# A change to a kernel

A Trainium2 kernel in Tile. Each change is traced through the code before it is run; then its result is given, and at the end why.

## The inputs

From the reference program:

~~~python
D_MODEL = 1024
BATCH = 1
SEQ = 256
DEPTH = 2
N_EVEN = (DEPTH + 1) // 2
N_ODD = DEPTH // 2
POOL_WINDOWS = (2, 4, 8, 16)
POOL_GROUPS = len(POOL_WINDOWS)
POOL_GROUP_DIM = D_MODEL // POOL_GROUPS
SSM_EXPAND = 2
SSM_D_INNER = SSM_EXPAND * D_MODEL
SSM_HEAD_DIM = 64
SSM_N_HEADS = SSM_D_INNER // SSM_HEAD_DIM
SSM_N_GROUPS = 8
SSM_HEADS_PER_GROUP = SSM_N_HEADS // SSM_N_GROUPS
SSM_D_STATE = 128
SSM_CONV = 4
SSM_CHUNK = 128
SSM_BC_DIM = SSM_N_GROUPS * SSM_D_STATE
SSM_CONV_DIM = SSM_D_INNER + 2 * SSM_BC_DIM
SSM_IN_DIM = SSM_D_INNER + SSM_CONV_DIM + SSM_N_HEADS
D_FF_DENSE = 2816
N_EXPERTS = 8
TOP_K = 2
D_FF_EXPERT = 3584
NORM_EPS = 1e-6
SSM_NORM_EPS = 1e-5
DT_MIN = 1e-3
DT_MAX = 1e-1
kernel_name = "hybrid_pool_ssd_moe_trunk"
_drawn_inputs = setup_inputs
def setup_inputs(seed: int = 0) -> dict:
    key = jax.random.key(seed)
    ks = jax.random.split(key, 32)
    f32 = jnp.float32
    def nrm(k, shape, fan_in):
        return jax.random.normal(k, shape, f32) * (fan_in ** -0.5)
    def gain(k, shape):
        return 1.0 + 0.1 * jax.random.normal(k, shape, f32)
    dt0 = jnp.exp(jax.random.uniform(ks[14], (N_ODD, SSM_N_HEADS), f32)
                  * (np.log(DT_MAX) - np.log(DT_MIN)) + np.log(DT_MIN))
    dt_bias = dt0 + jnp.log(-jnp.expm1(-dt0))
    return {
        "x": jax.random.normal(ks[0], (BATCH, SEQ, D_MODEL), f32),
        "pool_norm_w": gain(ks[1], (N_EVEN, D_MODEL)),
        "pool_w": nrm(ks[2], (N_EVEN, POOL_GROUPS, POOL_GROUP_DIM, POOL_GROUP_DIM), POOL_GROUP_DIM),
        "pool_scale": 0.5 + 0.05 * jax.random.normal(ks[3], (N_EVEN, D_MODEL), f32),
        "dense_norm_w": gain(ks[4], (N_EVEN, D_MODEL)),
        "dense_w_gate": nrm(ks[5], (N_EVEN, D_MODEL, D_FF_DENSE), D_MODEL),
        "dense_w_up": nrm(ks[6], (N_EVEN, D_MODEL, D_FF_DENSE), D_MODEL),
        "dense_w_down": nrm(ks[7], (N_EVEN, D_FF_DENSE, D_MODEL), D_FF_DENSE),
        "ssd_norm_w": gain(ks[8], (N_ODD, D_MODEL)),
        "ssd_w_in": nrm(ks[9], (N_ODD, D_MODEL, SSM_IN_DIM), D_MODEL),
        "ssd_conv_w": 0.5 * jax.random.normal(ks[10], (N_ODD, SSM_CONV, SSM_CONV_DIM), f32),
        "ssd_conv_b": 0.02 * jax.random.normal(ks[11], (N_ODD, SSM_CONV_DIM), f32),
        "ssd_dt_bias": dt_bias,
        "ssd_a_log": jnp.log(jax.random.uniform(ks[12], (N_ODD, SSM_N_HEADS), f32, 1.0, 16.0)),
        "ssd_d": gain(ks[13], (N_ODD, SSM_N_HEADS)),
        "ssd_gate_norm_w": gain(ks[15], (N_ODD, SSM_D_INNER)),
        "ssd_w_out": nrm(ks[16], (N_ODD, SSM_D_INNER, D_MODEL), SSM_D_INNER),
        "moe_norm_w": gain(ks[17], (N_ODD, D_MODEL)),
        "moe_w_router": nrm(ks[18], (N_ODD, D_MODEL, N_EXPERTS), D_MODEL),
        "moe_w_gate": nrm(ks[19], (N_ODD, N_EXPERTS, D_MODEL, D_FF_EXPERT), D_MODEL),
        "moe_w_up": nrm(ks[20], (N_ODD, N_EXPERTS, D_MODEL, D_FF_EXPERT), D_MODEL),
        "moe_w_down": nrm(ks[21], (N_ODD, N_EXPERTS, D_FF_EXPERT, D_MODEL), D_FF_EXPERT),
        "final_norm_w": gain(ks[22], (D_MODEL,)),
    }
def setup_inputs(seed=0):
    import zlib
    import numpy as np
    out = dict(_drawn_inputs(seed))
    spreads = {}
    factors = {}
    for name, (base, spread) in spreads.items():
        noise = np.random.default_rng([zlib.crc32(name.encode()), seed]).standard_normal(out[name].shape)
        drawn = base * np.exp(spread * noise) if base else spread * noise
        out[name] = __import__('jax').numpy.asarray(drawn.astype(out[name].dtype))
    for name, factor in factors.items():
        out[name] = (out[name] * factor).astype(out[name].dtype)
    return out
~~~

## The kernel

This version passes the check below. Parts that the changes do not touch are left out, as marked.

~~~python
from contextlib import ExitStack
import concourse.bass as bass
import concourse.tile as tile
from concourse import mybir
from concourse._compat import with_exitstack
F32 = mybir.dt.float32
F32R = mybir.dt.float32r
BF16 = mybir.dt.bfloat16
I32 = mybir.dt.int32
AF = mybir.ActivationFunctionType
ALU = mybir.AluOpType
AX = mybir.AxisListType
P = 128
D = 1024
T = 256
WINDOWS = (2, 4, 8, 16)
NFD = 11
NPAIR = 4
NE = 8
NFB = 7
NEG = -1e30
C_PN, C_GN, C_CB, C_CW, C_DTB, C_AL, C_MN, C_RT = 0, 8, 24, 56, 184, 185, 186, 194
C_ID = 258
C_IOTA, C_INV, C_TRI8 = C_ID + 128, C_ID + 256, C_ID + 320
NCOL = C_ID + 384
# ... lines 26 to 32 stand in the diff
class Stream:
    def __init__(self, nc, unit, chunks):
        self.nc, self.chunks = nc, chunks
        self.pools, self.of, self.cur, self.total, self.clock = [], {}, [], 0, 0
        self.add_pool(unit, NU)
        self.nd = self.ns = self.nu = 0
        self.raw, self.parts = {}, {}
        self.used = self.live = self.reserve = 0
        self.look = 2
        self.pool_every = 0
    def add_pool(self, pool, n):
        self.pools.append((pool, [0] * n))
        self.total += n
    def get(self, shape, dt=F32):
# ... lines 47 to 49 left out
        times.pop(0)
        t = pool.tile(shape, dt, tag="u", name="u")
        self.of[id(t)] = (t, times)
        return t
    def put(self, *tiles):
        for t in tiles:
            self.clock += 1
            self.of.pop(id(t))[1].append(self.clock)
            self.used -= 1
    def pump(self, to=1 << 30):
        while self.nd < min(len(self.chunks), to):
            if self.total - self.used <= max(0, self.look + 1 - self.live) + 1 + self.reserve:
                break
            src, scale = self.chunks[self.nd]
            t = self.get([P, src.shape[-1]])
# ... lines 65 to 67 left out
    def ahead(self, to):
        while self.ns < min(to, len(self.chunks)):
            i = self.ns
            src, scale = self.chunks[i]
            n = src.shape[-1]
            if i not in self.raw:
                self.pump(i + 1)
            raw = self.raw.pop(i)
            hi, lo = self.get([P, n], F32R), self.get([P, n], F32R)
            for p, s in enumerate(range(0, n, D)):
                c = slice(s, s + D)
                if scale is None:
                    self.nc.scalar.activation(hi[:, c], raw[:, c], AF.Copy)
                    on_pool = p == 1 and self.pool_every and i % self.pool_every == 0
                    eng = self.nc.gpsimd if on_pool else self.nc.vector
                    eng.tensor_sub(lo[:, c], raw[:, c], hi.bitcast(F32)[:, c])
                else:
                    w = scale[s // D]
                    self.nc.scalar.activation(hi[:, c], raw[:, c], AF.Copy, scale=w)
# ... lines 87 to 93 left out
    def next(self, k, look=None):
        self.ahead(self.nu + 1 + (self.look if look is None else look))
        hi, lo = self.parts.pop(self.nu)
        self.cur.append((hi, lo))
        self.nu += 1
        return (hi.rearrange("p (k f) -> p k f", k=k), lo.rearrange("p (k f) -> p k f", k=k))
    def done(self, n=1):
        for _ in range(n):
            self.put(*self.cur.pop(0))
        self.live -= n
        self.pump()
@with_exitstack
def trunk_kernel(ctx, tc, x, cols, bands, cbf, rows, dskip, poolw, dgate, dup, ddown, wdt, wxbc, wz, wout,
                 mgate, mup, mdown, out, stop=None):
    nc = tc.nc
    cst = ctx.enter_context(tc.tile_pool(name="cst", bufs=1))
    unit = ctx.enter_context(tc.tile_pool(name="unit", bufs=NU))
    qp = ctx.enter_context(tc.tile_pool(name="qp", bufs=NQ))
    sm = ctx.enter_context(tc.tile_pool(name="sm", bufs=1))
    psA = ctx.enter_context(tc.tile_pool(name="psA", bufs=4, space=bass.MemoryType.PSUM))
    psB = ctx.enter_context(tc.tile_pool(name="psB", bufs=4, space=bass.MemoryType.PSUM))
    ctx.enter_context(tc.manual_schedule())
    mm, act, dve, pool = nc.tensor.matmul, nc.scalar.activation, nc.vector, nc.gpsimd
    def pa(shape=(P, 512), dt=F32):
        return psA.tile(list(shape), dt, tag="a", name="a")
    def pb(shape=(P, 512), dt=F32):
        return psB.tile(list(shape), dt, tag="b", name="b")
    def q(shape=(P, 512), dt=F32):
        return qp.tile(list(shape), dt, tag="q", name="q")
    small_n = [0]
    def small(shape, dt=F32, bufs=1):
        small_n[0] += 1
        return sm.tile(list(shape), dt, name=f"s{small_n[0]}")
    xs = cst.tile([P, 2, D], F32, name="xs")
    col = cst.tile([P, NCOL], F32, name="col")
    cb = cst.tile([P, NBF], BF16, name="cb")
    rowp = ctx.enter_context(tc.tile_pool(name="rowp", bufs=1))
    def row(i, eng=None, pool=None):
        t = (pool or rowp).tile([P, D], F32, tag="row", name="row")
        (eng or nc.scalar).dma_start(t, bass.AP(tensor=rows.tensor, offset=rows.offset + i * D,
                                                ap=[[0, P], [1, D]]))
        return t
    core_scope = ctx.enter_context(ExitStack())
    padp = core_scope.enter_context(tc.tile_pool(name="padp", bufs=1))
    qap = core_scope.enter_context(tc.tile_pool(name="qap", bufs=NQA))
    def qa(shape=(P, 512), dt=F32):
        return qap.tile(list(shape), dt, tag="qa", name="qa")
    xv = x.rearrange("(t p) d -> p t d", p=P)
    for t in range(2):
        nc.sync.dma_start(xs[:, t], xv[:, t])
    dsk = cst.tile([P, 32], F32, name="dsk")
    chunks = [(poolw, None)]
    order = []
    for f in range(NFD):
        order += [dgate[f], dup[f]]
        if f:
            order.append(ddown[f - 1])
    order.append(ddown[NFD - 1])
    for j in range(NPAIR):
        order += [wz[2 * j], wz[2 * j + 1]] + [wdt] * (j == 0)
        order += [wxbc[8 + j], wxbc[12 + j], wxbc[2 * j], wxbc[2 * j + 1]]
    chunks += [(a, None) for a in order]
    for o in range(8):
        chunks.append((wout[o], [col[:, C_GN + 2 * o + e:C_GN + 2 * o + e + 1] for e in range(2)]))
    nbs = NE * NFB
    def gu(src, b):
        return [(src[b // NFB, b % NFB, h], None) for h in range(2)]
    chunks += gu(mgate, 0) + gu(mup, 0)
    for b in range(nbs):
# ... lines 163 to 168 stand in the diff
    iota1 = col[:, C_IOTA:C_IOTA + P]
    eps6 = cst.tile([P, 1], F32, name="eps6")
    eps5 = cst.tile([P, 1], F32, name="eps5")
    dve.memset(eps6, 1e-6)
    dve.memset(eps5, 1e-5)
    def table(f):
        act(small([P, 1]), eps6, f)
    def mean_square(src, junk, parts, h, on_act=True):
        c = slice(h * 512, (h + 1) * 512)
        if on_act:
            act(junk[:, c], src[:, c], AF.Square, accum_out=parts[:, h:h + 1])
        else:
            dve.scalar_tensor_tensor(junk[:, c], src[:, c], 1.0, src[:, c], op0=ALU.mult, op1=ALU.mult,
                                     accum_out=parts[:, h:h + 1])
    def rstd(parts):
        s1, rs = small([P, 1]), small([P, 1])
        dve.tensor_add(s1, parts[:, 0:1], parts[:, 1:2])
        act(s1, s1, AF.Sqrt, scale=1.0 / D, bias=eps6)
        dve.reciprocal(rs, s1)
        return rs
    def hilo(hi, lo, src):
        act(hi, src, AF.Copy)
        dve.tensor_sub(lo, src, hi.bitcast(F32))
    def norm(t, w, junk, add):
        parts = small([P, 2])
        for h in range(2):
            add(t, h)
            mean_square(xs[:, t], junk, parts, h)
        rs = rstd(parts)
        for h in range(2):
            c = slice(h * 512, (h + 1) * 512)
            dve.scalar_tensor_tensor(junk[:, c], xs[:, t, c], rs, w[:, c], op0=ALU.mult, op1=ALU.mult)
    def norm_T(t, junk, th, tl):
        for kk in range(2):
            ps = pb((P, 4, P))
            for k in range(4):
                nc.tensor.transpose(ps[:, k], junk[:, (4 * kk + k) * P:(4 * kk + k + 1) * P], ident)
            d = (slice(None), slice(4 * kk, 4 * kk + 4), slice(t * P, (t + 1) * P))
            hilo(th[d], tl[d], ps)
    def wst(ps, wh, wl, f, xh, xl, ks):
        n = len(ks)
        for i, k in enumerate(ks):
            c = slice(f * P, (f + 1) * P)
# ... lines 212 to 214 left out
    def rows_mm(acc, lh, ll, wh, wl, start, stop):
        for h in range(2):
            c = slice(h * 512, (h + 1) * 512)
            mm(acc[h], lh, wh[:, c], start=start, stop=False)
            mm(acc[h], lh, wl[:, c], start=False, stop=False)
        for h in range(2):
            c = slice(h * 512, (h + 1) * 512)
            mm(acc[h], ll, wh[:, c], start=False, stop=stop)
# ... lines 223 to 225 left out
    st.look, st.pool_every = 4, 1
# ... lines 227 to 237 left out
    hh, hl = U([P, 2, D], F32R), U([P, 2, D], F32R)
# ... lines 239 to 255 left out
    act(s1, s1, AF.Sqrt, scale=1.0 / D, bias=eps6)
# ... lines 257 to 287 left out
    acc = [[pa(), pa()] for t in range(2)]
# ... lines 289 to 297 left out
    def add_pool(t, h):
        s = slice(h * 512, (h + 1) * 512)
        y = q()
        dve.tensor_mul(y, acc[t][h], w_scale[:, s])
        dve.tensor_add(xs[:, t, s], xs[:, t, s], y)
# ... lines 303 to 319 left out
        ps = pb((P, 2, 256))
# ... lines 321 to 343 left out
    acc = [[pa(), pa()] for t in range(2)]
    def down(f, parts, w=None, ts=(0, 1)):
        dh, dl = w or st.next(2)
# ... lines 347 to 354 left out
    st.look, st.pool_every = 2, 0
    for f in range(NFD):
# ... lines 357 to 360 left out
        hh, hl = q((P, 2, T), F32R), q((P, 2, T), F32R)
# ... lines 362 to 388 left out
    st.reserve = 2
    last = [st.next(2, 2), st.next(2, 2)]
    for i in range(2):
        down(NFD - 2 + i, parts[NFD - 2 + i], last[i], (0,))
    if stop == "dense":
        for i in range(2):
            down(NFD - 2 + i, parts[NFD - 2 + i], last[i], (1,))
# ... lines 396 to 398 left out
        return finish(xs)
    norm(0, w_ssd, xn[:, 0], add_acc)
    down(NFD - 2, parts[NFD - 2], last[0], (1,))
    norm_T(0, xn[:, 0], thz, tlz)
    down(NFD - 1, parts[NFD - 1], last[1], (1,))
    st.done(2)
    norm(1, w_ssd, xn[:, 1], add_acc)
    st.reserve, st.look = 2, 2
    th, tl = thz, tlz
    nega = cst.tile([P, 1], F32, name="nega")
    nc.scalar.dma_start(dsk, bass.AP(tensor=dskip.tensor, offset=dskip.offset, ap=[[0, P], [1, 32]]))
    acs3 = padp.tile([96, T], BF16, name="acs3")
    tmaj = padp.tile([P, 2, P], F32, name="tmaj")
    def dt_part():
        wh, wl = st.next(8)
        dps = pb((P, T))
        wst(dps, wh, wl, 0, th, tl, range(8))
        st.done()
        act(nega, col[:, C_AL:C_AL + 1], AF.Exp)
        pool.tensor_scalar(nega, nega, -1.0, None, op0=ALU.mult)
        v, e, r, s, s2, pz, relu, acs, stk = [qa((P, T)) for _ in range(9)]
        dve.tensor_scalar(v, dps, col[:, C_DTB:C_DTB + 1], None, op0=ALU.add)
        act(e, v, AF.Abs)
        act(e, e, AF.Exp, scale=-1.0)
        act(relu, v, AF.Relu)
        odd = (17, 15, 13, 11, 9, 7, 5, 3)
        kc = small([P, 8])
        for i, k in enumerate(odd):
            pool.memset(kc[:, i:i + 1], 1.0 / k)
        pool.tensor_scalar(r, e, 2.0, None, op0=ALU.add)
        yield
        dve.reciprocal(r, r)
        pool.tensor_mul(s, e, r)
        pool.tensor_mul(s2, s, s)
        pool.tensor_mul(pz, s2, kc[:, 0:1].to_broadcast([P, T]))
        for i in range(1, 8):
            pool.tensor_add(pz, pz, kc[:, i:i + 1].to_broadcast([P, T]))
            pool.tensor_mul(pz, pz, s2)
        pool.tensor_mul(pz, pz, s)
        pool.tensor_add(pz, pz, s)
        pool.tensor_add(pz, pz, pz)
        dt = v
        pool.tensor_add(dt, pz, relu)
        da, one = e, r
        pool.tensor_mul(da, dt, nega.to_broadcast([P, T]))
        pool.memset(one, 1.0)
        yield
        yield
# ... lines 447 to 452 stand in the diff
        for c in range(2):
            l = slice(c * P, (c + 1) * P)
            act(stk[64:96, l], acs[64:96, l], AF.Exp, scale=-1.0, bias=acs[64:96, c * P + 127:c * P + 128])
# ... lines 456 to 479 stand in the diff
    npad = [0]
    def xbc_chunk(ct0):
        wh, wl = st.next(8)
        ps = pb((P, 2, T))
        for c in range(2):
            wst(ps[:, c], wh, wl, c, th, tl, range(8))
        st.done()
        pad = pads[npad[0] % 2]
        npad[0] += 1
        act(pad[:, :, 4:], ps, AF.Copy)
        r = q((P, 2, T))
        w = [[col[:, C_CW + 4 * (ct0 + c) + k:C_CW + 4 * (ct0 + c) + k + 1] for k in range(4)] for c in range(2)]
        bias = [col[:, C_CB + ct0 + c:C_CB + ct0 + c + 1] for c in range(2)]
        act(r[:, 0], ps[:, 0], AF.Identity, scale=w[0][3], bias=bias[0])
        dve.tensor_scalar(r[:, 1], pad[:, 1, 4:], w[1][3], bias[1], op0=ALU.mult, op1=ALU.add)
        for k in range(3):
            for c in range(2):
                dve.scalar_tensor_tensor(r[:, c], pad[:, c, 1 + k:1 + k + T], w[c][k], r[:, c],
                                         op0=ALU.mult, op1=ALU.add)
        return r
    def z_tile(zps, t, i, wh, wl):
        l = slice(t * P, (t + 1) * P)
        for k in range(4):
            a, b = th[:, 4 * i + k, l], tl[:, 4 * i + k, l]
            mm(zps[t], a, wh[:, k], start=i == 0 and k == 0, stop=False)
            mm(zps[t], a, wl[:, k], start=False, stop=False)
            mm(zps[t], b, wh[:, k], start=False, stop=i == 1 and k == 3)
# ... lines 507 to 544 stand in the diff
                for h in range(4):
                    s = B_SEL + 4 * g + h
                    mm(ps[:, h], cb[:96, s:s + 1].to_broadcast([96, P]), acs3[:, c * P:(c + 1) * P],
                       start=False, stop=h == 3)
                w = qa((P, 4, P))
                for h in range(4):
                    act(w[:, h], ps[:, h], AF.Exp, bias=tmaj[:, c, 32 + 4 * g + h:33 + 4 * g + h])
                dve.tensor_mul(w, w, cbp[:, i, c, None, :].to_broadcast([P, 4, P]))
                W[i, c] = w
# ... lines 554 to 595 stand in the diff
    def step(n=1):
        while runs and n:
            try:
                next(runs[0])
            except StopIteration:
                runs.pop(0)
                n += 1
            n -= 1
    for j in range(NPAIR):
        zps = [pb(), pb()]
        if j == 0:
            zw = [st.next(4, 1), st.next(4, 0)]
# ... lines 608 to 610 left out
            free(xn)
# ... lines 612 to 614 left out
            st.done(2)
            dtg = dt_part()
            next(dtg)
        else:
            for i in range(2):
                wh, wl = st.next(4)
                for t in range(2):
                    z_tile(zps, t, i, wh, wl)
                st.done()
                if j == 1:
                    next(dtg, None) if i == 0 else step()
                    st.pool_every = 2
                else:
                    step()
        B = xbc_chunk(16 + 2 * j)
        if j < 2:
            next(dtg, None)
        step()
        C = xbc_chunk(24 + 2 * j)
        sz = [q(), q()]
        for t in range(2):
            act(sz[t], zps[t], AF.Silu)
        act(B, B, AF.Silu)
        act(C, C, AF.Silu)
        step()
        X = []
        for i in range(2):
            X.append(xbc_chunk(4 * j + 2 * i))
            act(X[i], X[i], AF.Silu)
            if j == 0:
                next(dtg, None)
            step()
        runs.append(core(j, B, C, X, sz))
    free(th, tl)
    rtw = col[:, C_RT:C_RT + 64].rearrange("p (k e) -> p k e", k=8)
    pool.tensor_mul(rtw, rtw, col[:, C_MN:C_MN + 8, None].to_broadcast([P, 8, 8]))
    lg = small([P, 2, 8])
    def add_out(t, h):
        s = slice(h * 512, (h + 1) * 512)
        dve.scalar_tensor_tensor(xs[:, t, s], acc[t][h], rgr[:, t:t + 1], xs[:, t, s], op0=ALU.mult, op1=ALU.add)
    def route_x(t, h):
        s = slice(h * 512, (h + 1) * 512)
        xw = q()
        pool.tensor_mul(xw, xs[:, t, s], w_moe[:, s])
        act(hnh[:, t, s], xw, AF.Copy)
        return lambda: dve.tensor_sub(hnl[:, t, s], xw, hnh.bitcast(F32)[:, t, s])
    def route_T(t):
        xT = [q((P, 4, P)), q((P, 4, P))]
        for kk in range(2):
            ps = pa((P, 4, P))
            for k in range(4):
                nc.tensor.transpose(ps[:, k], xs[:, t, (4 * kk + k) * P:(4 * kk + k + 1) * P], ident)
            (act(xT[kk], ps, AF.Copy) if kk else dve.tensor_copy(xT[kk], ps))
        return xT
    def route_l(t, xT):
        lps = pa((P, 8))
        for k in range(8):
            mm(lps, xT[k // 4][:, k % 4], rtw[:, k], start=k == 0, stop=k == 7)
        return lps
    def out_proj(o, w=None, ts=(0, 1)):
        wh, wl = w or st.next(2)
        yh, yl = yT[o // 4]
        for t in ts:
            l = slice(t * P, (t + 1) * P)
            for e in range(2):
                k = (2 * o + e) % 8
# ... lines 681 to 687 stand in the diff
        step(2 if o == 0 else 1)
        if o == 3:
            free(*yT[0])
    step(9)
    core_scope.close()
    st.add_pool(ctx.enter_context(tc.tile_pool(name="unit2", bufs=NU2)), NU2)
    table(AF.Sqrt)
    rg, rgr = small([P, 2]), small([P, 2])
    dve.tensor_reduce(rg, ssq, axis=AX.X, op=ALU.add)
    act(rg, rg, AF.Sqrt, scale=1.0 / 2048, bias=eps5)
    dve.reciprocal(rgr, rg)
    last = [st.next(2, 2), st.next(2, 1)]
    hnh, hnl = U([P, 2, D], F32R), U([P, 2, D], F32R)
    for i in range(2):
        out_proj(6 + i, last[i], (0,))
    sq2 = [small([P, 2]) for t in range(2)]
    junk = [q(), q()]
    for h in range(2):
        add_out(0, h)
        act(junk[0], xs[:, 0, h * 512:(h + 1) * 512], AF.Square, accum_out=sq2[0][:, h:h + 1])
    out_proj(6, last[0], (1,))
    xT = route_T(0)
    lps0 = route_l(0, xT)
    out_proj(7, last[1], (1,))
# ... lines 712 to 714 left out
    for h in range(2):
        add_out(1, h)
        act(junk[1], xs[:, 1, h * 512:(h + 1) * 512], AF.Square, accum_out=sq2[1][:, h:h + 1])
    free(*yT[1])
    st.done(2)
    st.look = 2
    if stop == "ssd":
        return finish(xs)
# ... lines 723 to 725 left out
    wps = pb()
# ... lines 727 to 729 left out
    cgt, ceq = small([P, 2, 8, 8]), small([P, 2, 8, 8])
    other = lg[:, :, None, :].to_broadcast([P, 2, 8, 8])
    own = lg[:, :, :, None].to_broadcast([P, 2, 8, 8])
# ... lines 733 to 735 left out
    dve.tensor_mul(ceq, ceq, tri8[:, None].to_broadcast([P, 2, 8, 8]))
    dve.tensor_add(cgt, cgt, ceq)
    rank = small([P, 2, 8])
    dve.tensor_reduce(rank, cgt, axis=AX.X, op=ALU.add)
    sel = selb = small([P, 2, 8], BF16)
    dve.tensor_scalar(selb, rank, 1.5, None, op0=ALU.is_lt)
    pps = pb((P, 2, 8))
# ... lines 743 to 746 left out
    cps = pb((P, 8))
    mm(cps, ones, selb[:, 0], start=True, stop=False)
    mm(cps, ones, selb[:, 1], start=False, stop=True)
    pos1 = cst.tile([P, 2, 8], F32, name="pos1")
    low[0]()
    dve.tensor_mul(pos1, pps, sel)
    comb = cst.tile([P, 2, 8, 2], F32, name="comb")
    flag = cst.tile([P, 1], I32, name="flag")
    def combine():
        rs2 = [rstd(sq2[t]) for t in range(2)]
        table(AF.Exp)
        top, den, ex = small([P, 2]), small([P, 2]), small([P, 2, 8])
        for t in range(2):
            dve.tensor_scalar(lg[:, t], lg[:, t], rs2[t], None, op0=ALU.mult)
            pool.tensor_copy(comb[:, t, :, 1], rs2[t].to_broadcast([P, 8]))
        dve.tensor_reduce(top, lg, axis=AX.X, op=ALU.max)
        dve.tensor_sub(ex, lg, top[:, :, None].to_broadcast([P, 2, 8]))
        act(ex, ex, AF.Exp)
        dve.tensor_mul(ex, ex, sel)
        dve.tensor_reduce(den, ex, axis=AX.X, op=ALU.add)
        dve.reciprocal(den, den)
        dve.tensor_mul(comb[:, :, :, 0], ex, den[:, :, None].to_broadcast([P, 2, 8]))
        cmx = small([P, 1])
        dve.tensor_reduce(cmx, cps, axis=AX.X, op=ALU.max)
        dve.tensor_scalar(flag, cmx, 128.5, None, op0=ALU.is_gt)
    w_fin = row(4)
    class Pair:
        pass
    def gather(e0, pos):
        pr = Pair()
        pr.D = q((P, 2, 2, P), F32R)
        dve.tensor_tensor(pr.D, iota1[:, None, None, :].to_broadcast([P, 2, 2, P]),
                          pos[:, :, e0:e0 + 2, None].to_broadcast([P, 2, 2, P]), op=ALU.is_equal)
        pr.h, pr.l = U([P, 8, T], F32R), U([P, 8, T], F32R)
        Dv = pr.D.rearrange("p t e s -> p t (e s)")
        if e0 == 0 and pos is pos1:
            low[1]()
            combine()
        yield pr
        for kk in range(4):
            ph, pl = pa((P, 2, T)), pb((P, 2, T))
            for src, ps in ((hnh, ph), (hnl, pl)):
                for k in range(2):
                    c = slice((2 * kk + k) * P, (2 * kk + k + 1) * P)
                    for t in range(2):
                        mm(ps[:, k], src[:, t, c], Dv[:, t], start=t == 0, stop=t == 1)
            act(pr.h[:, 2 * kk:2 * kk + 2], ph, AF.Copy)
            dve.tensor_copy(pr.l[:, 2 * kk:2 * kk + 2], pl)
            yield pr
        ps = pb((P, 2, 2))
        for e in range(2):
            for t in range(2):
                mm(ps[:, e], pr.D.bitcast(F32)[:, t, e], comb[:, t, e0 + e], start=t == 0, stop=t == 1)
        pr.g = small([P, 2, 2])
        dve.tensor_copy(pr.g, ps)
        yield pr
    def transposed_slots(pr, e):
# ... lines 804 to 822 stand in the diff
        return yh, yl
    def gmm(ps, pr, e):
        s = slice(e * P, (e + 1) * P)
        for i in range(2):
            wh, wl = st.next(4)
            for k in range(4):
                a, b = pr.h[:, 4 * i + k, s], pr.l[:, 4 * i + k, s]
                mm(ps, a, wh[:, k], start=i == 0 and k == 0, stop=False)
                mm(ps, a, wl[:, k], start=False, stop=False)
                mm(ps, b, wh[:, k], start=False, stop=i == 1 and k == 3)
            st.done()
    pair = {}
    pr = None
    gen = gather(0, pos1)
    for _ in range(5):
        pair[0] = next(gen)
    def G(b):
        ps = pa()
        gmm(ps, pair[b // NFB // 2], b // NFB % 2)
        return ps
    def Gs(b, ps):
        e = b // NFB
        sil = q()
        act(sil, ps, AF.Silu, scale=pair[e // 2].g[:, e % 2, 1:2])
        if b == nbs - 1:
            table(AF.Sqrt)
        return sil
    def Uk(b, sil):
        e = b // NFB
        ps = pa()
        gmm(ps, pair[e // 2], e % 2)
        dve.scalar_tensor_tensor(sil, ps, pair[e // 2].g[:, e % 2, 1:2], sil, op0=ALU.mult, op1=ALU.mult)
        return sil
    def Tr(h):
        ps = pb((P, 4, P))
        for k in range(4):
            nc.tensor.transpose(ps[:, k], h[:, k * P:(k + 1) * P], ident)
# ... lines 860 to 865 stand in the diff
    h = Uk(0, Gs(0, gps))
    pend = hnext = None
    gen = None
    acc = None
    for b in range(nbs):
        e, fb = b // NFB, b % NFB
        if e % 2 == 1 and e + 1 < NE:
            st.reserve = 2 if fb <= NFB - 4 else 0
        if b + 1 < nbs:
            sil = Gs(b + 1, G(b + 1))
        hh, hl = hnext or Tr(h)
        hnext = None
        if pend is not None:
            scatter(*pend)
            pend = None
        if e % 2 == 1 and fb == NFB - 4 and e + 1 < NE:
            gen = gather(e + 1, pos1)
        if gen is not None:
            if fb == NFB - 2:
                for pair[e // 2 + 1] in gen:
                    pass
                gen = None
            else:
                pair[e // 2 + 1] = next(gen)
        if b + 1 < nbs:
            h = Uk(b + 1, sil)
            if (b + 1) % (2 * NFB) == 2 * NFB - 1:
# ... lines 893 to 911 stand in the diff
    with tc.If(more > 0):
        pos2 = small([P, 2, 8])
# ... lines 914 to 923 stand in the diff
                    ps = pa()
                    for i in range(2):
                        w = U([P, 4, 512])
# ... lines 927 to 937 stand in the diff
                for k in range(4):
                    nc.tensor.transpose(ps[:, k], h[:, k * P:(k + 1) * P], ident)
                hT = q((P, 4, P))
                act(hT, ps, AF.Copy)
                for i in range(2):
                    w = U([P, 2, D])
                    nc.sync.dma_start(w.rearrange("p k f -> p (k f)"), mdown[e, fb, i])
# ... lines 945 to 972 stand in the diff
def layout(np, inputs):
    f32 = np.float32
    a = {k: np.asarray(v) for k, v in inputs.items()}
    r = {}
    r["x"] = a["x"].reshape(T, D)
    inv = np.ones((4, 16), f32)
    band = np.zeros((P, 4, 272), f32)
    tt = np.arange(P)[:, None]
    for g, w in enumerate(WINDOWS):
        to = np.arange(T)[None, :]
# ... lines 983 to 986 left out
        m = ((tt <= tt.T) & (tt > tt.T - w)).astype(f32) - np.where(tt == tt.T, w, 0)
# ... lines 988 to 990 left out
    ident = np.eye(P, dtype=f32)
# ... lines 992 to 994 left out
    r["cols"] = np.concatenate([
# ... lines 996 to 1000 left out
        ident, iota1, np.broadcast_to(inv.reshape(1, 64), (P, 64)), tri8], axis=1)
    bf = mybir.dt.np(BF16) if hasattr(mybir.dt, "np") else None
    if bf is None:
# ... lines 1004 to 1009 left out
    r["cbf"] = np.concatenate([ident, negm, tri, np.ones((P, P), f32), sel], axis=1).astype(bf)
    r["rows"] = np.concatenate([a[k].reshape(1, D) for k in
# ... lines 1012 to 1016 left out
    def kd(w, n):
        return w.reshape(n, 2, P, D).transpose(0, 2, 1, 3).reshape(n, P, 2048)
# ... lines 1019 to 1021 left out
    w_in = a["ssd_w_in"].reshape(D, 6176)
# ... lines 1023 to 1033 left out
def kernel(**inputs):
# ... lines 1035 to 1040 left out
    for name in _INS:
        v = np.ascontiguousarray(arrays[name])
        feed[f"in_{name}"] = v
        args.append(nc.dram_tensor(f"in_{name}", v.shape, mybir.dt.from_np(v.dtype), kind="ExternalInput").ap())
    args.append(nc.dram_tensor("out_0", (T, D), F32, kind="ExternalOutput").ap())
# ... lines 1046 to 1049 left out
~~~

## The check

Each version is built for the chip and then run in the instruction-level simulator with its race detector on. The run must end, and the outputs must be finite and agree with the reference within bounds. A version can fail by a data race, a semaphore race, a deadlock, NaN or inf, wrong values, a read of memory that it has not written, or a refusal by the build. The simulator fills memory that was never written with NaN and refuses most reads of bytes that still belong to an earlier tile. Tile gives a tile its slot at its first write; tiles of one tag take their slots in the order in which the code first writes them, while other ready work may be reordered; a deadlock over slots is found when the kernel is built.

## Change 1, to the kernel above

~~~diff
--- before.py
+++ after.py
@@ -26,7 +26,7 @@
 B_ID, B_NEG, B_TRI, B_ONE, B_SEL = 0, 128, 256, 384, 512
 NBF = 544
 NU = 17
-NQ = 13
+NQ = 12
 NQA = 15
 NU2 = 5
 NWARM = 16
@@ -163,6 +163,7 @@
         if b + 1 < nbs:
             chunks += gu(mgate, b + 1) + gu(mup, b + 1)
         chunks += gu(mdown, b)
+    chunks.append(chunks.pop(-3))
     st = Stream(nc, unit, chunks)
     U, free = st.get, st.put
     ident = col[:, C_ID:C_ID + P]
@@ -447,6 +448,14 @@
         for c in range(2):
             l = slice(c * P, (c + 1) * P)
             dve.tensor_tensor_scan(acs[:, l], one[:, l], da[:, l], 0.0, ALU.mult, ALU.add)
+        a1, a2 = qa((P, T), BF16), qa((P, T), BF16)
+        dve.tensor_copy(a1, acs)
+        pool.tensor_sub(s, acs, a1)
+        dve.tensor_copy(acs3[0:32], a1[0:32])
+        dve.tensor_copy(a2, s)
+        pool.tensor_sub(s2, s, a2)
+        dve.tensor_copy(acs3[32:64], a2[32:64])
+        dve.tensor_copy(acs3[64:96], s2[64:96])
         yield
         dve.tensor_copy(stk[0:32], dt[0:32])
         dve.tensor_scalar(stk[32:64], acs[32:64], -1.0, None, op0=ALU.mult)
@@ -456,24 +465,14 @@
         dve.tensor_mul(stk[64:96], stk[64:96], dt[64:96])
         act(stk[96:128], acs[96:128], AF.Exp)
         yield
-        a1, a2 = qa((P, T), BF16), qa((P, T), BF16)
-        dve.tensor_copy(a1, acs)
-        pool.tensor_sub(s, acs, a1)
-        dve.tensor_copy(acs3[0:32], a1[0:32])
-        dve.tensor_copy(a2, s)
-        pool.tensor_sub(s2, s, a2)
-        dve.tensor_copy(acs3[32:64], a2[32:64])
-        dve.tensor_copy(acs3[64:96], s2[64:96])
         ps = pa((P, 2, P))
         for c in range(2):
             nc.tensor.transpose(ps[:, c], stk[:, c * P:(c + 1) * P], ident)
         act(tmaj, ps, AF.Copy)
         yield
-    def hb(what, c, g):
-        o = what * 32 + 4 * g
-        if c is None:
-            return tmaj[:, :, o:o + 4, None].to_broadcast([P, 2, 4, 64])
-        return tmaj[:, c, o:o + 4, None].to_broadcast([P, 4, 64])
+    def hb(what, c, j):
+        o = what * 32 + 8 * j
+        return tmaj[:, c, o:o + 8, None].to_broadcast([P, 8, 64])
     pads = [padp.tile([P, 2, T + 4], F32, name=f"pad{i}") for i in range(2)]
     for p_ in pads:
         pool.memset(p_[:, :, 0:4], 0.0)
@@ -507,38 +506,38 @@
     yT = {}
     ssq = cst.tile([P, 2, NPAIR], F32, name="ssq")
     def core(j, B, C, X, sz):
-        gs = (2 * j, 2 * j + 1)
-        xdt, xd, xde, xts = [], [], [], []
         bps = pa((P, 2, P))
         for i in range(2):
             nc.tensor.transpose(bps[:, i], B[:, i, 0:P], ident)
         bt = qa((P, 2, P))
         act(bt, bps, AF.Copy)
-        for i, g in enumerate(gs):
+        xt = []
+        for c in range(2):
             ps = pa((P, 2, 2, P))
-            for c in range(2):
+            for i in range(2):
                 for s in range(2):
-                    nc.tensor.transpose(ps[:, c, s], X[i][:, s, c * P:(c + 1) * P], ident)
-            xt = qa((P, 2, 4, 64))
-            act(xt.rearrange("p c h d -> p (c h d)"), ps.rearrange("p c s d -> p (c s d)"), AF.Copy)
-            xts.append(xt)
+                    nc.tensor.transpose(ps[:, i, s], X[i][:, s, c * P:(c + 1) * P], ident)
+            xt.append(qa((P, 8, 64)))
+            act(xt[c].rearrange("p h d -> p (h d)"), ps.rearrange("p i s d -> p (i s d)"), AF.Copy)
         cbp = pa((P, 2, 2, P))
         for i in range(2):
             for c in range(2):
                 l = slice(c * P, (c + 1) * P)
                 mm(cbp[:, i, c], B[:, i, l], C[:, i, l], start=True, stop=True)
         yield
-        for xt, g in zip(xts, gs):
-            a, b, e = qa((P, 2, 4, 64)), qa((P, 2, 4, 64)), qa((P, 4, 64))
-            pool.tensor_mul(a, xt, hb(0, None, g))
-            pool.tensor_mul(e, xt[:, 0], hb(2, 0, g))
-            pool.tensor_mul(b, xt, dsk[:, None, 4 * g:4 * g + 4, None].to_broadcast([P, 2, 4, 64]))
-            xdt.append(a)
-            xd.append(b)
-            xde.append(e)
+        xdt, xd = [], []
+        for c in range(2):
+            xdt.append(qa((P, 8, 64)))
+            pool.tensor_mul(xdt[c], xt[c], hb(0, c, j))
+        xde = qa((P, 8, 64))
+        pool.tensor_mul(xde, xt[0], hb(2, 0, j))
+        for c in range(2):
+            xd.append(qa((P, 8, 64)))
+            pool.tensor_mul(xd[c], xt[c], dsk[:, 8 * j:8 * j + 8, None].to_broadcast([P, 8, 64]))
         W = {}
         for c in range(2):
-            for i, g in enumerate(gs):
+            for i in range(2):
+                g = 2 * j + i
                 ps = pa((P, 4, P))
                 mm(ps, cb[:, B_ID:B_ID + P], cb[:, None, B_NEG:B_NEG + P].to_broadcast([P, 4, P]),
                    start=True, stop=False)
@@ -554,42 +553,39 @@
             yield
         sps = pa((P, 2, 256))
         for i in range(2):
-            mm(sps[:, i], bt[:, i], xde[i].rearrange("p h d -> p (h d)"), start=True, stop=True)
+            mm(sps[:, i], bt[:, i], xde[:, 4 * i:4 * i + 4].rearrange("p h d -> p (h d)"), start=True, stop=True)
         S = qa((P, 2, 256))
         act(S, sps, AF.Copy)
-        y = [None, None]
-        yps = pa((P, 2, 4, 64))
+        def diag(c):
+            yps = pa((P, 8, 64))
+            for h in range(8):
+                mm(yps[:, h], W[h // 4, c][:, h % 4], xdt[c][:, h], start=True, stop=True)
+            return yps
+        def gated(c, eng):
+            yf = xd[c].rearrange("p h d -> p (h d)")
+            eng.tensor_mul(yf, yf, sz[c])
+            act(sz[c], yf, AF.Square, accum_out=ssq[:, c, j:j + 1])
+        yps = diag(0)
+        dve.tensor_add(xd[0], xd[0], yps)
+        gated(0, pool)
+        yield
+        ops = pa((P, 8, 64))
         for i in range(2):
-            for h in range(4):
-                mm(yps[:, i, h], W[i, 0][:, h], xdt[i][:, 0, h], start=True, stop=True)
-        y[0] = qa((P, 2, 4, 64))
-        for i in range(2):
-            dve.tensor_add(y[0][:, i], xd[i][:, 0], yps[:, i])
-        yield
-        ops = pa((P, 2, 4, 64))
-        for i in range(2):
-            mm(ops[:, i].rearrange("p h d -> p (h d)"), C[:, i, P:], S[:, i], start=True, stop=True)
-        y[1] = qa((P, 2, 4, 64))
-        for i, g in enumerate(gs):
-            dve.tensor_mul(y[1][:, i], ops[:, i], hb(3, 1, g))
-        yps = pa((P, 2, 4, 64))
-        for i in range(2):
-            for h in range(4):
-                mm(yps[:, i, h], W[i, 1][:, h], xdt[i][:, 1, h], start=True, stop=True)
-        for i in range(2):
-            pool.tensor_add(y[1][:, i], y[1][:, i], xd[i][:, 1])
-            dve.tensor_add(y[1][:, i], y[1][:, i], yps[:, i])
+            mm(ops[:, 4 * i:4 * i + 4].rearrange("p h d -> p (h d)"), C[:, i, P:], S[:, i], start=True, stop=True)
+        yo = qa((P, 8, 64))
+        dve.tensor_mul(yo, ops, hb(3, 1, j))
+        pool.tensor_add(xd[1], xd[1], yo)
+        yps = diag(1)
+        dve.tensor_add(xd[1], xd[1], yps)
+        gated(1, dve)
         yield
         if j % 2 == 0:
             yT[j // 2] = (U([P, 8, T], F32R), U([P, 8, T], F32R))
         yh, yl = yT[j // 2]
         for t in range(2):
-            yf = y[t].rearrange("p i h d -> p (i h d)")
-            pool.tensor_mul(yf, yf, sz[t])
-            act(sz[t], yf, AF.Square, accum_out=ssq[:, t, j:j + 1])
             ps = pa((P, 4, P))
             for k in range(4):
-                nc.tensor.transpose(ps[:, k], yf[:, k * P:(k + 1) * P], ident)
+                nc.tensor.transpose(ps[:, k], xd[t].rearrange("p h d -> p (h d)")[:, k * P:(k + 1) * P], ident)
             d = (slice(None), slice(4 * (j % 2), 4 * (j % 2) + 4), slice(t * P, (t + 1) * P))
             hilo(yh[d], yl[d], ps)
     runs = []
@@ -681,7 +677,7 @@
                 rows_mm(acc[t], yh[:, k, l], yl[:, k, l], wh[:, e], wl[:, e], o == 0 and e == 0, o == 7 and e == 1)
         if w is None:
             st.done()
-    st.reserve, st.look, st.pool_every = 2, 3, 3
+    st.reserve, st.look, st.pool_every = 2, 2, 3
     acc = [[pb(), pb()] for t in range(2)]
     for o in range(6):
         out_proj(o)
@@ -804,19 +800,22 @@
         ps = pb((P, 2, P))
         for t in range(2):
             nc.tensor.transpose(ps[:, t], pr.D.bitcast(F32)[:, t, e], ident)
-        dt = q((P, 2, P), F32R)
+        dt = sm.tile([P, 2, P], F32R, tag="dt", name="dt", bufs=2)
         act(dt, ps, AF.Copy)
         return dt
+    def scatter_part(dt, yh, yl, t, h):
+        ps = pa() if h else pb()
+        mm(ps, dt[:, t], yh[h], start=True, stop=False)
+        mm(ps, dt[:, t], yl[h], start=False, stop=True)
+        s = slice(h * 512, (h + 1) * 512)
+        dve.tensor_add(xs[:, t, s], xs[:, t, s], ps)
     def scatter(dt, yh, yl):
         for t in range(2):
             for h in range(2):
-                ps = pa() if h else pb()
-                mm(ps, dt[:, t], yh[h], start=True, stop=False)
-                mm(ps, dt[:, t], yl[h], start=False, stop=True)
-                s = slice(h * 512, (h + 1) * 512)
-                dve.tensor_add(xs[:, t, s], xs[:, t, s], ps)
-    def gate_out(acc, g):
-        yh, yl = [q(dt=F32R), q(dt=F32R)], [q(dt=F32R), q(dt=F32R)]
+                scatter_part(dt, yh, yl, t, h)
+    def gate_out(acc, g, y=None):
+        y = y or [q(dt=F32R) for _ in range(4)]
+        yh, yl = y[:2], y[2:]
         for h in range(2):
             act(yh[h], acc[h], AF.Copy, scale=g)
             dve.scalar_tensor_tensor(yl[h], acc[h], g, yh[h].bitcast(F32), op0=ALU.mult, op1=ALU.subtract)
@@ -860,6 +859,14 @@
         hh, hl = q((P, 4, P), F32R), q((P, 4, P), F32R)
         hilo(hh, hl, ps)
         return hh, hl
+    def D_half(b, i, acc, hh, hl):
+        dh, dl = st.next(2)
+        last = (b, i) == (nbs - 2, 1)
+        for k in range(2):
+            kk = 2 * i + k
+            rows_mm(acc, hh[:, kk], hl[:, kk], dh[:, k], dl[:, k], b % NFB == 0 and kk == 0,
+                    last and k == 1 if b >= nbs - 2 else b % NFB == NFB - 1 and kk == 3)
+        st.done()
     st.reserve = 0
     gps = G(0)
     next(gen)
@@ -893,19 +900,21 @@
                 free(pair[e // 2].h, pair[e // 2].l)
         if fb == 0:
             acc = [pb(), pb()]
+        pr = pair[e // 2]
+        if fb == NFB - 1:
+            dt = transposed_slots(pr, e % 2)
         for i in range(2):
             if b == nbs - 2 and i == 1:
-                hnext = Tr(h)
-            dh, dl = st.next(2)
-            for k in range(2):
-                kk = 2 * i + k
-                rows_mm(acc, hh[:, kk], hl[:, kk], dh[:, k], dl[:, k], fb == 0 and kk == 0, fb == NFB - 1 and kk == 3)
-            st.done()
-        if fb == NFB - 1:
-            pr = pair[e // 2]
-            dt = transposed_slots(pr, e % 2)
+                break
+            D_half(b, i, acc, hh, hl)
+        if b == nbs - 2:
+            held = (b, 1, acc, hh, hl)
+            hnext = Tr(h)
+        if fb == NFB - 1 and b < nbs - 1:
             pend = (dt,) + gate_out(acc, pr.g[:, e % 2, 0:1])
-    scatter(*pend)
+    D_half(*held)
+    yu = U([P, 4, 512], F32R)
+    yh, yl = gate_out(acc, pr.g[:, 1, 0:1], [yu[:, i] for i in range(4)])
     assert st.nu == len(chunks)
     more = nc.values_load(flag[0:1, 0:1], min_val=0, max_val=1,
                           skip_runtime_bounds_check_because="a comparison's result")
@@ -914,10 +923,10 @@
         dve.tensor_scalar(pos2, pos1, -128.0, None, op0=ALU.add)
         for e in range(NE):
             if e % 2 == 0:
-                for pr in gather(e, pos2):
+                for pr2 in gather(e, pos2):
                     pass
             s = slice((e % 2) * P, (e % 2) * P + P)
-            acc = [pb(), pb()]
+            acc2 = [pa(), pa()]
             for fb in range(NFB):
                 pss = []
                 for src in (mgate, mup):
@@ -927,11 +936,11 @@
                         nc.sync.dma_start(w.rearrange("p k f -> p (k f)"), src[e, fb, i])
                         for k in range(4):
                             kk = 4 * i + k
-                            mm(ps, pr.h.bitcast(F32)[:, kk, s], w[:, k], start=kk == 0, stop=False)
-                            mm(ps, pr.l.bitcast(F32)[:, kk, s], w[:, k], start=False, stop=kk == 7)
+                            mm(ps, pr2.h.bitcast(F32)[:, kk, s], w[:, k], start=kk == 0, stop=False)
+                            mm(ps, pr2.l.bitcast(F32)[:, kk, s], w[:, k], start=False, stop=kk == 7)
                         free(w)
                     pss.append(ps)
-                h, g = q(), pr.g[:, e % 2, 1:2]
+                h, g = q(), pr2.g[:, e % 2, 1:2]
                 act(h, pss[0], AF.Silu, scale=g)
                 dve.scalar_tensor_tensor(h, pss[1], g, h, op0=ALU.mult, op1=ALU.mult)
                 ps = pb((P, 4, P))
@@ -945,28 +954,32 @@
                     for k in range(2):
                         kk = 2 * i + k
                         for hf in range(2):
-                            mm(acc[hf], hT[:, kk], w[:, k, hf * 512:(hf + 1) * 512],
+                            mm(acc2[hf], hT[:, kk], w[:, k, hf * 512:(hf + 1) * 512],
                                start=fb == 0 and kk == 0, stop=fb == NFB - 1 and kk == 3)
                     free(w)
-            dt = transposed_slots(pr, e % 2)
-            scatter(dt, *gate_out(acc, pr.g[:, e % 2, 0:1]))
+            dt2 = transposed_slots(pr2, e % 2)
+            scatter(dt2, *gate_out(acc2, pr2.g[:, e % 2, 0:1]))
             if e % 2:
-                free(pr.h, pr.l)
+                free(pr2.h, pr2.l)
+    table(AF.Sqrt)
     ov = out.rearrange("(t p) d -> p t d", p=P)
     o = U([P, 2, D])
     jk = U([P, 2, D])
-    sq, sd, rs = [[small([P, 1]) for t in range(2)] for _ in range(3)]
-    table(AF.Sqrt)
-    dve.scalar_tensor_tensor(jk[:, 0], xs[:, 0], 1.0, xs[:, 0], op0=ALU.mult, op1=ALU.mult, accum_out=sq[0])
-    pool.tensor_mul(o[:, 1], xs[:, 1], w_fin)
-    act(jk[:, 1], xs[:, 1], AF.Square, accum_out=sq[1])
+    sq = [small([P, 2]) for t in range(2)]
     for t in range(2):
-        act(sd[t], sq[t], AF.Sqrt, scale=1.0 / D, bias=eps6)
-        dve.reciprocal(rs[t], sd[t])
-        if t == 0:
-            dve.scalar_tensor_tensor(o[:, 0], xs[:, 0], rs[0], w_fin, op0=ALU.mult, op1=ALU.mult)
-        else:
-            act(o[:, 1], o[:, 1], AF.Copy, scale=rs[1])
+        for h in range(2):
+            scatter_part(dt, yh, yl, t, h)
+            mean_square(xs[:, t], jk[:, t], sq[t], h)
+        if t:
+            pool.tensor_mul(o[:, 1], xs[:, 1], w_fin)
+    for t in range(2):
+        rs = rstd(sq[t])
+        for h in range(2):
+            s = slice(h * 512, (h + 1) * 512)
+            if t == 0:
+                dve.scalar_tensor_tensor(o[:, 0, s], xs[:, 0, s], rs, w_fin[:, s], op0=ALU.mult, op1=ALU.mult)
+            else:
+                act(o[:, 1, s], o[:, 1, s], AF.Copy, scale=rs)
         nc.sync.dma_start(ov[:, t], o[:, t])
 def _columns(v, n):
     return v.reshape(n, P).T
~~~

### Trace

1. Hunks in order.
- H1: `NQ` 13 to 12; pool `qp`, tag "q".
- H2: `chunks.append(chunks.pop(-3))` reorders the last weight chunks.
- H3, H4: the `a1`/`a2`/`acs3` block moves two `yield`s earlier in `dt_part`; `hb` takes pair `j`, 8 heads.
- H5, H6: `core` lays `xt`, `xdt`, `xd`, `xde` out per chunk as [P,8,64]; gating moves into `gated`; tags "qa", "a".
- H7: `st.look` 3 to 2.
- H8: `dt` moves from "q" to `sm` tag "dt", 2 slots; `scatter_part`; `gate_out` takes `y`.
- H9, H10: `D_half`; half 1 of block 54 is held until after block 55; `transposed_slots` runs earlier; `yu` from tag "u"; the last scatter is deferred.
- H11 to H13: names inside `tc.If` change; `acc2` moves from tag "b" to tag "a".
- H13: the last scatter follows the `If`, interleaved with the final norm by halves.

2. H2 against H10. `nbs` = 56. The list ended gate(55)x2, up(55)x2, down(54,0), down(54,1), down(55,0), down(55,1). Index -3 is down(54,1), so the tail becomes (54,0), (55,0), (55,1), (54,1). Consumption: b=54 takes G(55), Uk(55), `D_half(54,0)`, then breaks; b=55 takes halves 0 and 1; `D_half(*held)` takes the last. The orders agree and `st.nu == len(chunks)` holds.

3. Flags in `D_half`. Blocks 54 and 55 are expert 7, fb 5 and 6, sharing the `acc` made at b=49. `start` is true only at fb 0, kk 0. For b ≥ 54 `stop` is `last and k == 1`, true only in the held call, which is the last writer. `held` keeps block 54's `hh`, `hl`; kk = 2, 3 select the right slices. At b=54 `hnext = Tr(h)` uses h of block 55. `gate_out` then reads the completed sum with `pr.g[:, 1, 0:1]` of pair 3, which is expert 7.

4. H3. `s`, `s2` are last read in the polynomial, before the scan, and are free as scratch. `acs` is fully written by the scan directly above. `pool.tensor_sub(s, acs, a1)` is SBUF only. All ranges start on quadrant boundaries, one input each. `acs3` is written before any `core` reads it.

5. H5, H6 values. Heads of pair j are 8j..8j+7; group 2j+i owns 4(2j+i)..+3. `xt[c]` columns are (i, s, 128) = 8 heads x 64, so head h sits at i = h//4. `W[h // 4, c][:, h % 4]` and `xde[:, 4 * i:4 * i + 4]` match that. `hb(3, 1, 3)` reads columns 96+24..128, inside `tmaj`. `yps` is 512 fp32, one bank; each matmul is a complete group, and the Trainium skill, PSUM — Partial Sum Buffer, states that a first matmul clears bits and leaves the data. `xd[1]` = D·x + `yo` + diagonal, gated once. GpSimd operands (`xd`, `yo`, `sz`) are all SBUF; each VectorE add has one PSUM input.

6. Tag "qa", 15 slots. `core` allocates in all: `bt` 1, `xt` 2, `xdt` 2, `xde` 1, `xd` 2, `W` 4, `S` 1, `yo` 1 = 14; the earlier version had two `y` and a second `xde`, and no `yo`. `a1`, `a2` bring `dt_part` to 11 tiles, released before `core(0)` needs its peak.

7. H1, main loop. At fb=0 after an expert ends, "q" holds `D`, h, `sil`, `hh`, `hl` and four y tiles: 9, plus a new pair's `D` at most. `dt` has left the tag, which pays for the lost slot. At b=55: `D`, held `hh`/`hl`, `hnext` pair: 5. In `core` with `xbc_chunk`: B, C, two X, two `sz` per pair, two pairs overlapping, 12 at worst; `sz` now releases earlier, in `gated`. The dense lines 362 to 388 are left out, so their count cannot be formed.

8. Tag "dt", 2 slots. Expert 0's `dt` is written at b=6 and read by `scatter(*pend)` at b=7; expert 6's is released at b=49. Expert 7's `dt`, written at b=55, is read after the `If`. Inside, `dt2` has the one remaining slot, and each `dt2` is scattered before the next is written. One slot suffices.

9. Tag "b" in the main loop at fb=6: `acc` 2, `Tr` ps, the transpose ps of `transposed_slots`: 4 of 4, the two transients each freed by reads independent of later PE work. After `gate_out` into `yu`, `acc` is released before the `If`.

10. H12: does tag "a" (4 slots) suffice inside the `If`? `acc2` gets its slots at first write, the down matmul of fb 0, and holds 2 until `gate_out`. From fb 1: gate ps, up ps, `acc2` x2 = 4. The gate ps is read by the Silu, the up ps by the multiply; both release before fb+1 writes new ones, and the transpose uses "b". At expert end `gate_out` reads `acc2` before `scatter_part` writes its `pa()` tile. `gather` for e=2 uses `ph` from "a" after `acc2` is released. The demand is exactly 4 and never 5.

11. Tiles crossing the `If`: `yu`, `dt`, `xs`, `w_fin`, `eps6`. `yu` is never passed to `free`, so `Stream` does not hand its slot out; it is [P,4,512] fp32, 8 KiB, the size of a unit. `yu[:, 0:2]` are written by ScalarE, `yu[:, 2:4]` by VectorE, all four before any read. Inside the block "u" needs `pr2.h`, `pr2.l` and `w`, against 22 units minus `hnh`, `hnl`, `yu`. The renames keep `pr`, `dt`, `yh`, `yl` intact; `h`, `s`, `e` are overwritten but rebound afterwards. Adding expert 7 after the overflow part only reorders sums into `xs`. The body of `get`, lines 47 to 49, is left out.

12. H13. For t=0, h=0: `scatter_part` adds into `xs[:, 0, 0:512]`, then `mean_square` squares that half into `sq[0][:, 0]`; four trips fill both columns of both `sq`. `rstd` adds two columns and scales by 1/D with `eps6`. `o[:, 1]` is written by GpSimd after both t=1 scatters, then scaled; `o[:, 0]` by halves; each DMA reads a fully written row block. PSUM alternates "b" and "a", one bank each.

13. Space: "q" loses 2048 B per partition, "dt" adds 2x1024 B; the two cancel. H7 only shortens prefetch.

14. No fault was found: chunk order, flags, indices and slot counts close. The tight places are "q" at 12 (partly unseen) and "a" at exactly 4 in the `If`. The riskiest new access is the read of `yu` and `dt` after the `If`; it is closed by `gate_out(acc, pr.g[:, 1, 0:1], ...)` writing all four slices beforehand and `bufs=2` on "dt". A slot deadlock at build is the remaining possibility. The forecast is a pass.

Verdict before the run: it passes the check (chance of passing: 72 in 100).

### Result

The version deadlocked.

~~~text
DeadlockException: Deadlock detected!
Tile u_12504 (needed by I-12498, BassTileConditionalBlock from kernel.py::921) is waiting for a slot of tag 'u' (without tag= or offset=, a tile's tag is its name) of pool 'unit' (bufs=17); only 3 of that tag's slots are held (by u_12486, u_4363, u_4364), but this control-flow block can't start until as many are free as its body uses.
If the tiles on a line above must be live at the same time, raise bufs= for their tag or give some of them another tag.
  line 1059, in kernel: with tile.TileContext(nc) as tc:
~~~

## Trying a fix

The message says that the block opened by `with tc.If(more > 0):` waits for slots of tag 'u' in pool 'unit': 17 slots, three held, so 14 free are too few for its body. `u_4363` and `u_4364` are likely `hnh` and `hnl`, which `gather` reads inside; `u_12486` is likely `yu`, whose reads now follow the block. The earlier version held no `yu` there. So `yu = U([P, 4, 512], F32R)` set the fault off. The repair has to hold `yu` outside the tags that the body rotates through. One unit moves from `NU2` to a pool of its own, so the space stays equal. The last `dt` makes the same slip: it holds one of two "dt" slots while `dt2` needs that tag; it gets a separate tag.

~~~diff
--- before.py
+++ after.py
@@ -29,5 +29,5 @@
 NQ = 12
 NQA = 15
-NU2 = 5
+NU2 = 4
 NWARM = 16
 class Stream:
@@ -688,4 +688,5 @@
     core_scope.close()
     st.add_pool(ctx.enter_context(tc.tile_pool(name="unit2", bufs=NU2)), NU2)
+    lastp = ctx.enter_context(tc.tile_pool(name="lastp", bufs=1))
     table(AF.Sqrt)
     rg, rgr = small([P, 2]), small([P, 2])
@@ -797,9 +798,9 @@
         dve.tensor_copy(pr.g, ps)
         yield pr
-    def transposed_slots(pr, e):
+    def transposed_slots(pr, e, tag="dt"):
         ps = pb((P, 2, P))
         for t in range(2):
             nc.tensor.transpose(ps[:, t], pr.D.bitcast(F32)[:, t, e], ident)
-        dt = sm.tile([P, 2, P], F32R, tag="dt", name="dt", bufs=2)
+        dt = sm.tile([P, 2, P], F32R, tag=tag, name=tag, bufs=1)
         act(dt, ps, AF.Copy)
         return dt
@@ -903,5 +904,5 @@
         pr = pair[e // 2]
         if fb == NFB - 1:
-            dt = transposed_slots(pr, e % 2)
+            dt = transposed_slots(pr, e % 2, "dlast" if b == nbs - 1 else "dt")
         for i in range(2):
             if b == nbs - 2 and i == 1:
@@ -914,5 +915,5 @@
             pend = (dt,) + gate_out(acc, pr.g[:, e % 2, 0:1])
     D_half(*held)
-    yu = U([P, 4, 512], F32R)
+    yu = lastp.tile([P, 4, 512], F32R, name="yu")
     yh, yl = gate_out(acc, pr.g[:, 1, 0:1], [yu[:, i] for i in range(4)])
     assert st.nu == len(chunks)
~~~

At the block, 'unit' holds only `hnh` and `hnl`, leaving 15 slots, and "dt" is free because `dlast` carries the surviving tile. Space is unchanged: four units plus `yu` replace five, and two single slots replace two of one tag. The new risk is a stream of 21 units instead of 22; `pump` counts against `total` and keeps `reserve`, so this should hold. A hidden fault after the block remains possible. A pass is likelier than not. Chance of passing: 80 in 100.

The patched version passed the check.

The run confirms that with `yu` in `lastp` and the last `dt` under its own tag the block gets its slots; the patched version was not run on a chip. The patch cures the fault for the check. It gives up one stream unit and the second "dt" slot. No run tested the `dlast` hunk alone. "rotates through" rests on inference: `get` is partly left out.

## Why change 1 failed

The deciding rule comes from the message: a control-flow block waits at its entry, counted per tag and pool, until as many slots are free as its body uses. Before the change `scatter(*pend)` ended the last expert ahead of the block, so no output tile of the main loop stayed live across it.

On a chip. The build stops while the instructions are being ordered, so no program exists and nothing reaches a chip.

The trace in hindsight. Step 11 stood at the place and closed it wrongly: "Inside the block "u" needs `pr2.h`, `pr2.l` and `w`, against 22 units minus `hnh`, `hnl`, `yu`". It counted the tiles live at once, as in straight-line code, and it added `unit` (17) and `unit2` (5), which are separate pools. The printed code showed the new situation: `yu` is written before `tc.If`, untouched inside, read after it, and shares its allocator `U` with 344 tiles of the body (336 `w` and 8 `pr2.h`/`pr2.l`). That called for asking what the block needs free at entry.

Step 8, "One slot suffices", rests on the same assumption: eight `dt2` tiles share tag "dt" with the held `dt`. Whether that would have stopped the build too was not run; the patched version separates the tags. Step 14 closed the read of `yu` and `dt` after the `If` with the earlier writes and `bufs=2` on "dt", not with what the block needs at entry. It named "q" and "a" as tight, where the patched version changes neither `NQ` nor `acc2`; it did rightly leave a slot deadlock at build open.

Step 11's "all four before any read" is also inexact, without bearing on the fault: `gate_out` reads `yh[h].bitcast(F32)` to form `yl[h]`. So is its "rebound afterwards" for `e`, which the code after the block neither binds nor reads.

To carry over. When a change keeps a tile live past the entry of a control-flow block such as `tc.If`, check whether the body allocates from the same pool and tag. By the message, the block can't start until as many slots are free as its body uses, counted per tag and pool, and that can exceed the minimum number live at once.
